# A change to a kernel

A Trainium2 kernel in Tile. Each change is traced through the code before it is run; then its result is given, and at the end why.

## The inputs

From the reference program:

~~~python
D_MODEL = 1024
BATCH = 1
SEQ = 256
DEPTH = 2
N_MEM = 256
POOL_WIDTH = 256
POOL_GROUPS = 4
POOL_GROUP_DIM = POOL_WIDTH // POOL_GROUPS
POOL_WINDOWS = (2, 4, 8, 16)
DA_HEADS = 4
DA_HEAD_DIM = 64
DA_V_DIM = 2 * DA_HEAD_DIM
DA_WIDTH = DA_HEADS * DA_V_DIM
CA_HEADS = 4
CA_HEAD_DIM = 64
CA_WIDTH = CA_HEADS * CA_HEAD_DIM
IN_SPLITS = (POOL_WIDTH, POOL_WIDTH + DA_WIDTH, POOL_WIDTH + 2 * DA_WIDTH, POOL_WIDTH + 3 * DA_WIDTH)
IN_WIDTH = POOL_WIDTH + 3 * DA_WIDTH + CA_WIDTH
N_BRANCH = 3
D_FF = 2816
ROPE_THETA = 500000.0
ROPE_DIM = DA_HEAD_DIM // 4
Q_BLOCK = 128
NORM_EPS = 1e-6
LAMBDA_STD = 0.1
kernel_name = "hybrid_pool_diffattn_memxattn_macaron_encoder"
_drawn_inputs = setup_inputs
def setup_inputs(seed: int = 0) -> dict:
    key = jax.random.key(seed)
    ks = jax.random.split(key, 32)
    f32 = jnp.float32
    def nrm(k, shape, fan_in):
        return jax.random.normal(k, shape, f32) * (fan_in ** -0.5)
    def gain(k, shape):
        return 1.0 + 0.05 * jax.random.normal(k, shape, f32)
    L, D = DEPTH, D_MODEL
    return {
        "x": jax.random.normal(ks[0], (BATCH, SEQ, D), f32),
        "mem": jax.random.normal(ks[1], (BATCH, N_MEM, D), f32),
        "positions": jnp.broadcast_to(jnp.arange(SEQ, dtype=jnp.int32), (BATCH, SEQ)),
        "ffn1_pre_g": gain(ks[2], (L, D)),
        "ffn1_w_up": nrm(ks[3], (L, D, 2 * D_FF), D),
        "ffn1_w_down": nrm(ks[4], (L, D_FF, D), D_FF),
        "ffn1_post_g": gain(ks[5], (L, D)),
        "mix_pre_g": gain(ks[6], (L, D)),
        "w_in": nrm(ks[7], (L, D, IN_WIDTH), D),
        "pool_w": nrm(ks[8], (L, POOL_GROUPS, POOL_GROUP_DIM, POOL_GROUP_DIM), POOL_GROUP_DIM),
        "pool_scale": gain(ks[9], (L, POOL_WIDTH)),
        "da_lambda_q1": LAMBDA_STD * jax.random.normal(ks[10], (L, DA_HEAD_DIM), f32),
        "da_lambda_k1": LAMBDA_STD * jax.random.normal(ks[11], (L, DA_HEAD_DIM), f32),
        "da_lambda_q2": LAMBDA_STD * jax.random.normal(ks[12], (L, DA_HEAD_DIM), f32),
        "da_lambda_k2": LAMBDA_STD * jax.random.normal(ks[13], (L, DA_HEAD_DIM), f32),
        "da_subln_g": gain(ks[14], (L, DA_V_DIM)),
        "mem_norm_g": gain(ks[15], (L, D)),
        "w_mem_kv": nrm(ks[16], (L, D, 2 * CA_WIDTH), D),
        "w_gate": nrm(ks[17], (L, D, N_BRANCH * D), D),
        "b_gate": 0.01 * jax.random.normal(ks[18], (L, N_BRANCH * D), f32),
        "w_br_pool": nrm(ks[19], (L, POOL_WIDTH, D), POOL_WIDTH),
        "w_br_da": nrm(ks[20], (L, DA_WIDTH, D), DA_WIDTH),
        "w_br_ca": nrm(ks[21], (L, CA_WIDTH, D), CA_WIDTH),
        "w_out": nrm(ks[22], (L, D, D), D),
        "mix_post_g": gain(ks[23], (L, D)),
        "ffn2_pre_g": gain(ks[24], (L, D)),
        "ffn2_w_up": nrm(ks[25], (L, D, 2 * D_FF), D),
        "ffn2_w_down": nrm(ks[26], (L, D_FF, D), D_FF),
        "ffn2_post_g": gain(ks[27], (L, D)),
    }
def setup_inputs(seed=0):
    import zlib
    import numpy as np
    out = dict(_drawn_inputs(seed))
    spreads = {}
    factors = {}
    for name, (base, spread) in spreads.items():
        noise = np.random.default_rng([zlib.crc32(name.encode()), seed]).standard_normal(out[name].shape)
        drawn = base * np.exp(spread * noise) if base else spread * noise
        out[name] = __import__('jax').numpy.asarray(drawn.astype(out[name].dtype))
    for name, factor in factors.items():
        out[name] = (out[name] * factor).astype(out[name].dtype)
    return out
~~~

## The kernel

This version passes the check below.

~~~python
import math
from contextlib import ExitStack
import concourse.bass as bass
import concourse.tile as tile
from concourse import mybir
from concourse.masks import make_identity
from concourse._compat import with_exitstack
F32 = mybir.dt.float32
F32R = mybir.dt.float32r
BF16 = mybir.dt.bfloat16
I32 = mybir.dt.int32
AF = mybir.ActivationFunctionType
ALU = mybir.AluOpType
AX = mybir.AxisListType
P = 128
D = 1024
KT = D // P
S = 256
DEPTH = 2
D_FF = 2816
NUP = D_FF // P
NPR = NUP // 2
EPS = 1e-6
MAGIC = 12582912.0
TURN = 6.283185
HEADS = 4
QSCALE = 64 ** -0.5
WARM = 11
FINE = 5
T_DOWN = 26
T_UP = 36
T_ROPE = 13
T_SC = (242, 336)
PLAN = [[(t[0], int(t[1:])) for t in plan.split()] for plan in (
    "u2 d0 u3 d1 u4 d2 u5 d3 u6 d4 u7 d5 u8 d6 u9 d7 u10",
    "s0 d0 u3 d1 u4 d2 g5 d3 d4 u7 d5 u8 d6 u9 d7 u10",
)]
T_KT = (200, 222)
T_DA = (186, 210, 278, 302)
T_PV = (193, 218, 285, 310)
T_LN = (232, 324)
T_CA = (372, 396)
T_CAV = (391, 402)
N_CST = 2 * S + 16 + 80
@with_exitstack
def encoder_kernel(ctx, tc, x_d, xt_d, mem_d, memt_d, pos_d, w_d, gains_d, cols_d, lamv_d, poolw_d, cst_d, out_d):
    nc = tc.nc
    PSUM = bass.MemoryType.PSUM
    const = ctx.enter_context(tc.tile_pool(name="const", bufs=1))
    rawp = ctx.enter_context(tc.tile_pool(name="rawp", bufs=5))
    wts = ctx.enter_context(tc.tile_pool(name="wts", bufs=5))
    xts = ctx.enter_context(tc.tile_pool(name="xts", bufs=2))
    hids = ctx.enter_context(tc.tile_pool(name="hids", bufs=12))
    s4 = ctx.enter_context(tc.tile_pool(name="s4", bufs=2))
    s2 = ctx.enter_context(tc.tile_pool(name="s2", bufs=8))
    gbp = ctx.enter_context(tc.tile_pool(name="gbp", bufs=2))
    small = ctx.enter_context(tc.tile_pool(name="small", bufs=8))
    accp = ctx.enter_context(tc.tile_pool(name="accp", bufs=4, space=PSUM))
    mmp = ctx.enter_context(tc.tile_pool(name="mmp", bufs=2, space=PSUM))
    def acc_bank():
        return accp.tile([P, 512], F32, name="acc")
    def ma_bank():
        return mmp.tile([P, 512], F32, name="ma")
    def mb_bank():
        return mmp.tile([P, 512], F32, name="mb")
    def t2(shape=(P, 512), dt=F32):
        return s2.tile(list(shape), dt, name="s2")
    def sm(n):
        return small.tile([P, n], F32, name="sm")
    x = [const.tile([P, D], F32, name=f"x{c}") for c in range(2)]
    def load_x(c):
        for b in range(2):
            fs = slice(b * 512, (b + 1) * 512)
            nc.sync.dma_start(out=x[c][:, fs], in_=x_d[c * P:(c + 1) * P, fs])
    def gain(row):
        g = gbp.tile([P, D], F32, name="gain")
        nc.sync.dma_start(out=g, in_=gains_d[row].partition_broadcast(P))
        return g
    nxt = [0, 0]
    first_low, first_high = [], []
    raws = []
    fine = [0]
    def load_unit(parts=1):
        raw = rawp.tile([P, 2048], F32, name="raw")
        n = 2048 // parts
        for i in range(parts):
            nc.sync.dma_start(out=raw[:, i * n:(i + 1) * n], in_=w_d[nxt[0]][:, i * n:(i + 1) * n])
        nxt[0] += 1
        raws.append(raw)
    def next_raw():
        if not raws:
            load_unit()
        return raws.pop(0)
    def split_unit(raw, parts):
        h = wts.tile([P, 2048], F32R, name="wh")
        l = wts.tile([P, 2048], F32R, name="wl")
        n = 2048 // parts
        for s in range(parts):
            cs = slice(s * n, (s + 1) * n)
            high = nc.scalar.copy(out=h[:, cs], in_=raw[:, cs])
            low = nc.vector.tensor_tensor(out=l[:, cs], in0=raw[:, cs], in1=h.bitcast(F32)[:, cs], op=ALU.subtract)
            if nxt[1] < 2:
                first_low.append(low)
                first_high.append(high)
        nxt[1] += 1
        return h, l
    def next_unit():
        parts = 4 if fine[0] > 0 else 2
        fine[0] -= 1
        return split_unit(next_raw(), parts)
    mhalf = const.tile([P, 4], F32, name="mhalf")
    nc.gpsimd.memset(mhalf, -0.5)
    ident = const.tile([P, P], F32, name="ident")
    make_identity(nc, ident)
    def issue_after(late, early):
        for i in late:
            tc.add_manual_dep(i.ins, early.ins.name, mybir.DependencyInfo(mybir.DependencyClass.NoSync, mybir.DependencyReason.DATA),
                              reason="issue order")
    def in_order(ins):
        for early, late in zip(ins, ins[1:]):
            issue_after([late], early)
    def rsqrt(v, n, r=None):
        r = sm(n) if r is None else r
        nc.gpsimd.tensor_tensor(out=r, in0=v, in1=mhalf[:, :n], op=ALU.pow)
        return r
    def rstd_of(halves, fold=1.0, between=None, into=None, listed=False):
        s, sq = sm(2), []
        for i, h in enumerate(halves):
            junk = small.tile([P, 512], BF16, name="junk", bufs=2)
            sq.append(nc.scalar.activation(out=junk, in_=h, func=AF.Square, scale=fold / 32.0, accum_out=s[:, i:i + 1]))
        v = sm(1)
        var = nc.vector.tensor_scalar(out=v, in0=s[:, 0:1], scalar1=s[:, 1:2], scalar2=fold * fold * EPS, op0=ALU.add, op1=ALU.add)
        if between:
            between(var)
        r = rsqrt(v, 1, into)
        return (var, sq) if listed else r
    def split(ps, h, l):
        high = nc.scalar.copy(out=h, in_=ps)
        return high, nc.vector.tensor_tensor(out=l, in0=ps, in1=h.bitcast(F32), op=ALU.subtract)
    def halves(t):
        return [t[:, 0:512], t[:, 512:1024]]
    def xt_pair():
        t = xts.tile([P, 2, 2, KT, P], F32R, name="xhl")
        return t[:, 0], t[:, 1], t.rearrange("p s c k t -> p (s c) k t")
    def gained_split(out, src, col):
        high = nc.scalar.activation(out=out[0], in_=src, func=AF.Copy, scale=col)
        return high, nc.vector.scalar_tensor_tensor(out=out[1], in0=src, scalar=col, in1=out[0].bitcast(F32), op0=ALU.mult, op1=ALU.subtract)
    def load_tokens(c, b):
        t = hids.tile([P, 4, P], F32, name="hid")
        nc.sync.dma_start(out=t, in_=xt_d[c][:, b * 512:(b + 1) * 512].rearrange("p (k t) -> p k t", t=P))
        return t
    def first_tokens(c, b, t, xx):
        cols = [3 * DEPTH + 4 * b + k for k in range(4)]
        return [gained_split((xx[0][:, c, 4 * b + k, :], xx[1][:, c, 4 * b + k, :]), t[:, k, :], colt[:, cols[k]:cols[k] + 1]) for k in range(4)]
    def pre_norm(c, src, g, xx, keep):
        xh, xl, _ = xx
        xn = s4.tile([P, D], F32, name="s4")
        def gained(var):
            for b in range(2):
                fs = slice(b * 512, (b + 1) * 512)
                issue_after([nc.vector.tensor_tensor(out=xn[:, fs], in0=src[b], in1=g[:, fs], op=ALU.mult)], var)
        r = rstd_of(src, 1.0, gained)
        for b in range(2):
            fs = slice(b * 512, (b + 1) * 512)
            nc.vector.tensor_scalar(out=xn[:, fs], in0=xn[:, fs], scalar1=r, scalar2=None, op0=ALU.mult)
        def turn():
            tps = []
            for b in range(2):
                ps = mb_bank()
                for k in range(4):
                    i = 4 * b + k
                    tps.append(nc.tensor.transpose(out=ps[:, k * P:(k + 1) * P], in_=xn[:, i * P:(i + 1) * P], identity=ident))
                pv = ps.rearrange("p (k t) -> p k t", t=P)
                split(pv, xh[:, c, b * 4:b * 4 + 4, :], xl[:, c, b * 4:b * 4 + 4, :])
                if keep is not None:
                    keep[c, b] = t2()
                    nc.scalar.copy(out=keep[c, b], in_=ps)
            return tps
        return turn
    def post_norm(c, banks, g, half_step):
        ts = [t2(), t2()]
        def gained(var):
            for b in range(2):
                nc.vector.tensor_tensor(out=ts[b], in0=banks[b], in1=g[:, b * 512:(b + 1) * 512], op=ALU.mult)
        r = rstd_of(banks, 2.0 if half_step else 1.0, gained)
        for b in range(2):
            fs = slice(b * 512, (b + 1) * 512)
            nc.vector.scalar_tensor_tensor(out=x[c][:, fs], in0=ts[b], scalar=r, in1=x[c][:, fs], op0=ALU.mult, op1=ALU.add)
    def mm3(out, pairs, first=True, last=True):
        n = 3 * len(pairs)
        done = []
        i = 0
        for (ah, al), (bh, bl) in pairs:
            for lhsT, rhs in ((ah, bh), (ah, bl), (al, bh)):
                done.append(nc.tensor.matmul(out=out, lhsT=lhsT, rhs=rhs, start=(first and i == 0), stop=(last and i == n - 1)))
                i += 1
        return done
    def kview(w):
        return w[0].rearrange("p (k m) -> p k m", k=KT), w[1].rearrange("p (k m) -> p k m", k=KT)
    def form_a(out, w, ms, xx):
        wh, wl = kview(w)
        return mm3(out, [((wh[:, k, ms], wl[:, k, ms]), (xx[0][:, :, k, :], xx[1][:, :, k, :])) for k in range(KT)])
    def form_a2(out, w, ms, xx):
        wh, wl = kview(w)
        full, low = out, out[:, 0:S]
        for k in range(KT):
            todo = [(full, wh, xx[2][:, :, k, :]), (low, wl, xx[2][:, 0:2, k, :])]
            if k == KT - 1:
                todo.reverse()
            for o, ww, rhs in todo:
                nc.tensor.matmul(out=o, lhsT=ww[:, k, ms], rhs=rhs, start=(k == 0 and o is full), stop=(k == KT - 1 and o is full))
    def form_b(out, w, c, xx):
        wh, wl = kview(w)
        return mm3(out, [((xx[0][:, c, k, :], xx[1][:, c, k, :]), (wh[:, k, :], wl[:, k, :])) for k in range(KT)])
    def half_b(w, i, c, xx):
        wh, wl = (t.rearrange("p (k m) -> p k m", k=4) for t in w)
        return [((xx[0][:, c, 4 * i + k, :], xx[1][:, c, 4 * i + k, :]), (wh[:, k, :], wl[:, k, :])) for k in range(4)]
    def form_b2(out, lo, hi, c, xx):
        return mm3(out, half_b(lo, 0, c, xx) + half_b(hi, 1, c, xx))
    def rows_chunk(c, banks, todo, lhs_of, first, last):
        done = []
        for b in range(2):
            fs = slice(b * 512, (b + 1) * 512)
            for (w, kk) in todo:
                wh = w[0].rearrange("p (k m) -> p k m", k=2)
                wl = w[1].rearrange("p (k m) -> p k m", k=2)
                for k in range(2):
                    ah, al = lhs_of(c, kk, k)
                    for i, (a, ww) in enumerate(((ah, wh), (ah, wl), (al, wh))):
                        done.append(nc.tensor.matmul(
                            out=banks[b], lhsT=a, rhs=ww[:, k, fs],
                            start=(kk == first and k == 0 and i == 0),
                            stop=(kk == last and k == 1 and i == 2),
                        ))
        return done
    def tail(banks, todo, lhs_of, first, last, g_post, half_step, finish, between):
        for c in range(2):
            if banks[c] is None:
                banks[c] = [acc_bank(), acc_bank()]
            done = rows_chunk(c, banks[c], todo, lhs_of, first, last)
            if c == 0:
                between()
            if c == 1 and tps:
                issue_after(tps, done[T_DOWN])
            post_norm(c, banks[c], g_post, half_step)
            tps = finish(c)
        return tps
    def ffn(i, xx, late, kept, g_post, finish, ahead, raw_rstd=None):
        fine[0] = FINE
        hid = {}
        acc = [[None, None], [None, None]]
        def lhs_of(c, kk, k):
            return hid[kk][0][:, c, k, :], hid[kk][1][:, c, k, :]
        pending = []
        def flush(leave=0):
            while len(pending) > leave:
                pending.pop(0)()
        def down(p):
            w = next_unit()
            if p == 0:
                for c in range(2):
                    acc[c] = [acc_bank(), acc_bank()]
            for c in range(2):
                rows_chunk(c, acc[c], [(w, p)], lhs_of, 0, NPR - 1)
                flush(1 - c)
        def turned(hn, c, ps):
            def turn():
                tp = mb_bank()
                n = 2 * len(ps)
                for u in range(n):
                    nc.tensor.transpose(out=tp[:, u * P:(u + 1) * P], in_=hn[:, u * P:(u + 1) * P], identity=ident)
                for j, p in enumerate(ps):
                    if p not in hid:
                        hid[p] = (hids.tile([P, 2, 2, P], F32R, name="hid"), hids.tile([P, 2, 2, P], F32R, name="hid"))
                    tv = tp[:, j * S:(j + 1) * S].rearrange("p (u t) -> p u t", u=2)
                    split(tv, hid[p][0][:, c], hid[p][1][:, c])
            pending.append(turn)
        def swiglu(p, c, ps):
            sg, hn = t2((P, S)), t2((P, S))
            if raw_rstd:
                nc.scalar.activation(out=sg, in_=ps[:, 0:S], func=AF.Silu, scale=raw_rstd[c])
                nc.vector.scalar_tensor_tensor(out=hn, in0=ps[:, S:2 * S], scalar=raw_rstd[c], in1=sg, op0=ALU.mult, op1=ALU.mult)
            else:
                nc.scalar.activation(out=sg, in_=ps[:, 0:S], func=AF.Silu)
                nc.vector.tensor_tensor(out=hn, in0=ps[:, S:2 * S], in1=sg, op=ALU.mult)
            turned(hn, c, [p])
        def up(p, c, ws, bank=ma_bank):
            ps = bank()
            now = form_b2(ps, ws[0], ws[1], c, xx)
            flush()
            swiglu(p, c, ps)
            return now
        def up_both(p):
            ws = (next_unit(), next_unit())
            for c in range(2):
                up(p, c, ws)
        def product(out, at, w, first=True, last=True):
            wv = [t.rearrange("p (k m) -> p k m", k=4) for t in w]
            return mm3(out, [(at(k), (wv[0][:, k, :], wv[1][:, k, :])) for k in range(4)], first, last)
        def tokens(c, b):
            return lambda k: (xx[0][:, c, 4 * b + k, :], xx[1][:, c, 4 * b + k, :])
        def add(out, a, b):
            nc.vector.tensor_tensor(out=out, in0=a, in1=b, op=ALU.add)
        if kept:
            sums = xts.tile([P, 2, 4 * 4, P], F32R, name="xhl")
            def summed(j):
                return lambda k: (sums[:, 0, 4 * j + k, :], sums[:, 1, 4 * j + k, :])
        def token_sums():
            a11, a12, a21, a22 = (kept[c, b] for c in range(2) for b in range(2))
            s1 = t2()
            nc.vector.tensor_tensor(out=s1, in0=a22, in1=a21, op=ALU.subtract)
            nc.vector.tensor_tensor(out=a21, in0=a11, in1=a21, op=ALU.subtract)
            nc.vector.scalar_tensor_tensor(out=a11, in0=s1, scalar=-1.0, in1=a11, op0=ALU.mult, op1=ALU.subtract)
            nc.vector.scalar_tensor_tensor(out=a12, in0=a11, scalar=-1.0, in1=a12, op0=ALU.mult, op1=ALU.subtract)
            for j, t in enumerate((s1, a11, a21, a12)):
                split(t.rearrange("p (k t) -> p k t", t=P), sums[:, 0, 4 * j:4 * j + 4, :], sums[:, 1, 4 * j:4 * j + 4, :])
        def group(p, start):
            def turn(c, value, gate):
                nc.scalar.activation(out=gate, in_=gate, func=AF.Silu)
                nc.vector.scalar_tensor_tensor(out=value, in0=value, scalar=-1.0, in1=gate, op0=ALU.mult, op1=ALU.mult)
                turned(value, c, [p, p + 1])
            if start:
                ws = (next_unit(), next_unit())
                done = up(p, 0, ws, acc_bank)
                w11, w21 = next_raw(), next_raw()
                a, e = ma_bank(), ma_bank()
                done += product(a, tokens(0, 0), split_unit(w11, 2))
                done += product(e, tokens(0, 1), split_unit(w21, 2))
                issue_after(late, done[T_UP])
                s, g0 = t2(), t2()
                nc.scalar.copy(out=s, in_=a)
                add(g0, s, e)
                up(p, 1, ws, acc_bank)
                p += 1
                token_sums()
                w12, w22 = next_raw(), next_raw()
            else:
                w11, w12, w22, w21 = (next_raw() for _ in range(4))
                a = ma_bank()
                product(a, tokens(0, 0), split_unit(w11, 2))
                flush()
                s = t2()
                nc.scalar.copy(out=s, in_=a)
            add(w11, w11, w12)
            d = mb_bank()
            product(d, summed(0), split_unit(w11, 2))
            flush()
            add(w11, w11, w22)
            add(w12, w12, w22)
            b = mb_bank()
            product(b, summed(1), split_unit(w11, 2))
            u2, u3 = t2(), t2()
            add(u2, s, b)
            c = ma_bank()
            product(c, summed(2), split_unit(w12, 2))
            add(u3, u2, c)
            add(u2, u2, d)
            if not start:
                e, g0 = ma_bank(), s
                product(e, tokens(0, 1), split_unit(w21, 2))
                add(g0, s, e)
            v1 = t2()
            add(v1, u3, d)
            add(w21, w21, w11)
            g = ma_bank()
            if start:
                product(g, tokens(1, 1), split_unit(w21, 2))
                add(u3, u3, g)
                turn(1, v1, u3)
            f = mb_bank()
            product(f, summed(3), split_unit(w22, 2))
            add(u2, u2, f)
            turn(0, u2, g0)
            if not start:
                product(g, tokens(1, 1), split_unit(w21, 2))
                add(u3, u3, g)
                turn(1, v1, u3)
        def up_first(p, ws):
            banks = [ma_bank(), ma_bank()]
            for j, w in enumerate(ws):
                for c in range(2):
                    mm3(banks[c], half_b(w, j, c, xx), j == 0, j == 1)
            for c in range(2):
                swiglu(p, c, banks[c])
        if raw_rstd:
            ws = [(next_unit(), next_unit())]
            hs, ls = first_high, first_low
            (ha, la), (hb, lb), (hc, lc), (hd, ld) = (zip(*late[c, b]) for b in range(2) for c in range(2))
            in_order([*ha, *hs[0:4], *hb, *hc, hs[4], hs[5], *hd, *hs[6:8]])
            in_order([*la, *ls[0:4], *lb, *lc, ls[4], ls[5], *ld, *ls[6:8]])
            ws.append((next_unit(), next_unit()))
            for c in range(2):
                rstd_of(halves(x[c]), 1.0, None, raw_rstd[c])
            up_first(0, ws[0])
            for c in range(2):
                up(1, c, ws[1], acc_bank)
        for n, (what, p) in enumerate(PLAN[bool(kept)]):
            if what == "d":
                down(p)
            elif what == "u":
                up_both(p)
            else:
                group(p, what == "s")
            if not kept and n == 5:
                ahead()
        if kept:
            ahead()
        todo = [(next_unit(), p) for p in range(NPR - 3, NPR)]
        return tail(acc, todo, lhs_of, 0, NPR - 1, g_post, True, finish, flush)
    cst = const.tile([P, N_CST], F32, name="cst")
    colt = const.tile([P, DEPTH * 3 + KT + DEPTH * KT], F32, name="colt")
    rst = const.tile([P, 2], F32, name="rst")
    rmem = const.tile([P, 2], F32, name="rmem")
    lamt = const.tile([P, DEPTH * 2], F32, name="lamt")
    lams = const.tile([P, DEPTH * 2], F32, name="lams")
    lamc = const.tile([P, DEPTH], F32, name="lamc")
    gsub = const.tile([P, DEPTH], F32, name="gsub")
    csd = const.tile([P, 2, 16], F32, name="csd")
    snd = const.tile([P, 2, 16], F32, name="snd")
    lam_init = [0.8 - 0.6 * math.exp(-0.3 * l) for l in range(DEPTH)]
    def setup():
        nc.sync.dma_start(out=cst, in_=cst_d)
        lv = t2((P, DEPTH, 2, 2, 64))
        nc.sync.dma_start(out=lv.rearrange("p l i j d -> p (l i j d)"), in_=lamv_d.partition_broadcast(P))
        pos_i = const.tile([P, 2], I32, name="pos_i")
        nc.sync.dma_start(out=pos_i, in_=pos_d)
        prod = t2((P, DEPTH, 2, 64))
        nc.vector.tensor_tensor(out=prod, in0=lv[:, :, :, 0, :], in1=lv[:, :, :, 1, :], op=ALU.mult)
        nc.vector.reduce_sum(out=lams, in_=prod.rearrange("p l i d -> p (l i) d"), axis=AX.X)
        pf = sm(2)
        nc.vector.tensor_copy(out=pf, in_=pos_i)
        inv = cst[:, 2 * S:2 * S + 16].rearrange("p (c f) -> p c f", c=2)
        rc = cst[:, 2 * S + 16:2 * S + 96].rearrange("p (j n) -> p j n", j=5)
        ang = t2((P, 2, 8))
        nc.vector.tensor_tensor(out=ang, in0=inv, in1=pf.unsqueeze(2).broadcast_to([P, 2, 8]), op=ALU.mult)
        angf = ang.rearrange("p c f -> p (c f)")
        pieces = t2((P, 3, 16))
        pb = const.tile([P, 2, 16], BF16, name="pb")
        for i in range(2):
            nc.vector.tensor_copy(out=pb[:, i, :], in_=angf)
            nc.vector.tensor_copy(out=pieces[:, i, :], in_=pb[:, i, :])
            nc.vector.tensor_tensor(out=angf, in0=angf, in1=pieces[:, i, :], op=ALU.subtract)
        nc.vector.tensor_copy(out=pieces[:, 2, :], in_=angf)
        pr = t2((P, 3, 5, 16))
        for i in range(3):
            nc.vector.tensor_tensor(out=pr[:, i], in0=rc, in1=pieces[:, i, :].unsqueeze(1).broadcast_to([P, 5, 16]), op=ALU.mult)
        prf = pr.rearrange("p i j n -> p (i j n)")
        tmp = t2((P, 240))
        def fract(t, tm):
            nc.vector.tensor_scalar(out=tm, in0=t, scalar1=MAGIC, scalar2=None, op0=ALU.add)
            nc.vector.tensor_scalar(out=tm, in0=tm, scalar1=-MAGIC, scalar2=None, op0=ALU.add)
            nc.vector.tensor_tensor(out=t, in0=t, in1=tm, op=ALU.subtract)
        fract(prf, tmp)
        turns = const.tile([P, 32], F32, name="turns")
        nc.vector.reduce_sum(out=turns[:, 0:16], in_=pr.rearrange("p i j n -> p n (i j)"), axis=AX.X)
        fract(turns[:, 0:16], tmp[:, 0:16])
        nc.vector.tensor_scalar(out=turns[:, 16:32], in0=turns[:, 0:16], scalar1=0.25, scalar2=None, op0=ALU.add)
        fract(turns[:, 16:32], tmp[:, 16:32])
        tv = turns.rearrange("p (z c f) -> p z c f", z=2, c=2)
        nc.scalar.activation(out=snd[:, :, 8:16], in_=tv[:, 0], func=AF.Sin, scale=TURN)
        nc.scalar.activation(out=snd[:, :, 0:8], in_=tv[:, 0], func=AF.Sin, scale=-TURN)
        nc.scalar.activation(out=csd[:, :, 0:8], in_=tv[:, 1], func=AF.Sin, scale=TURN)
        nc.vector.tensor_copy(out=csd[:, :, 8:16], in_=csd[:, :, 0:8])
    def preload(func, after):
        t = sm(1)
        i = nc.scalar.activation(out=t, in_=mhalf[:, 0:1], func=func)
        if after is not None:
            issue_after([i], after)
        return i
    def softmax_exp(banks, z):
        mx = sm(4)
        for m, b in enumerate(banks):
            nc.vector.reduce_max(out=mx[:, 2 * m:2 * m + 2], in_=b.rearrange("p (h k) -> p h k", h=2), axis=AX.X)
        nm = sm(4)
        nc.vector.tensor_scalar(out=nm, in0=mx, scalar1=-QSCALE, scalar2=None, op0=ALU.mult)
        es = []
        for m, b in enumerate(banks):
            e = t2((P, 2, S))
            for hh in range(2):
                i = 2 * m + hh
                last_exp[0] = nc.scalar.activation(out=e[:, hh, :], in_=b[:, hh * S:(hh + 1) * S], func=AF.Exp,
                                                   scale=QSCALE, bias=nm[:, i:i + 1], accum_out=z[:, i:i + 1])
            es.append(e)
        return es
    last_exp = [None]
    def lambdas():
        nc.scalar.activation(out=lamt, in_=lams, func=AF.Exp)
        for l in range(DEPTH):
            nc.vector.tensor_scalar(out=lamc[:, l:l + 1], in0=lamt[:, 2 * l:2 * l + 1], scalar1=lamt[:, 2 * l + 1:2 * l + 2],
                                    scalar2=lam_init[l], op0=ALU.subtract, op1=ALU.add)
            g = nc.vector.tensor_scalar(out=gsub[:, l:l + 1], in0=colt[:, l * 3 + 2:l * 3 + 3], scalar1=1.0 - lam_init[l], scalar2=None, op0=ALU.mult)
            issue_after([g], first_low[3])
        nc.vector.tensor_scalar(out=lamc, in0=lamc, scalar1=-1.0, scalar2=None, op0=ALU.mult)
    def transposed(a, ins):
        tp = mb_bank()
        for hh in range(2):
            for kt in range(2):
                i = hh * 2 + kt
                ins.append(nc.tensor.transpose(out=tp[:, i * P:(i + 1) * P], in_=a[:, hh, kt * P:(kt + 1) * P], identity=ident))
        at = t2((P, 2, 2, P))
        nc.scalar.copy(out=at.rearrange("p h k q -> p (h k q)"), in_=tp)
        return at
    def mem_scale():
        for c in range(2):
            m = []
            for b in range(2):
                t = hids.tile([P, 512], F32, name="hid")
                nc.sync.dma_start(out=t, in_=mem_d[c * P:(c + 1) * P, b * 512:(b + 1) * 512])
                m.append(t)
            rstd_of(m, 1.0, None, rmem[:, c:c + 1])
    def mem_gain(l):
        mm = xt_pair()
        for b in range(4):
            t = hids.tile([P, 2, 2, P], F32, name="hid")
            nc.sync.dma_start(out=t, in_=memt_d[:, b * 512:(b + 1) * 512].rearrange("p (k c t) -> p k c t", k=2, c=2))
            for i in range(2):
                k = 2 * b + i
                col = 3 * DEPTH + KT + KT * l + k
                gained_split((mm[0][:, :, k, :], mm[1][:, :, k, :]), t[:, i], colt[:, col:col + 1])
        return mm
    def mix(l, xx, late, mm, finish):
        fine[0] = FINE
        if l == 0:
            lambdas()
        colb = l * 3
        qkT = wts.tile([P, 2, 2, HEADS, P], F32, name="wh")
        qT, kT = qkT[:, 0], qkT[:, 1]
        kv = wts.tile([P, 2048], F32, name="wl")
        v = kv[:, 0:1024].rearrange("p (c m) -> p c m", c=2)
        qc = kv[:, 1024:1536].rearrange("p (t s) -> p t s", t=2)
        kc = kv[:, 1536:2048].rearrange("p (t s) -> p t s", t=2)
        held = rawp.tile([P, 2048], F32, name="raw")
        vc, up, pooled, pw = (held[:, a:b].rearrange("p (t s) -> p t s", t=2) for a, b in ((0, 512), (512, 1056), (1056, 1568), (1568, 1824)))
        nc.sync.dma_start(out=pw, in_=poolw_d[l])
        ws = [next_unit() for _ in range(4)]
        done, wait = [], []
        for c in range(2):
            qk = s4.tile([P, D], F32, name="s4")
            for p in range(2):
                ps = ma_bank()
                now = form_b2(ps, ws[2 * p], ws[2 * p + 1], c, xx)
                done += now
                if c == 0 and p == 1:
                    issue_after(late, done[T_UP])
                issue_after(wait, now[T_ROPE])
                wait = []
                nc.scalar.copy(out=qk[:, p * 512:(p + 1) * 512], in_=ps)
            g = qk.rearrange("p (g d) -> p g d", d=64)
            a = t2((P, 16, 16))
            b = t2((P, 16, 16))
            nc.vector.tensor_tensor(out=a, in0=g[:, :, 0:16], in1=csd[:, c, :].unsqueeze(1).broadcast_to([P, 16, 16]), op=ALU.mult)
            nc.vector.tensor_tensor(out=b[:, :, 0:8], in0=g[:, :, 8:16], in1=snd[:, c, 0:8].unsqueeze(1).broadcast_to([P, 16, 8]), op=ALU.mult)
            nc.vector.tensor_tensor(out=b[:, :, 8:16], in0=g[:, :, 0:8], in1=snd[:, c, 8:16].unsqueeze(1).broadcast_to([P, 16, 8]), op=ALU.mult)
            nc.vector.tensor_tensor(out=g[:, :, 0:16], in0=a, in1=b, op=ALU.add)
            for dst, off in ((qT, 0), (kT, 512)):
                tp = mb_bank()
                for h in range(HEADS):
                    wait.append(nc.tensor.transpose(out=tp[:, h * P:(h + 1) * P], in_=qk[:, off + h * P:off + (h + 1) * P], identity=ident))
                nc.scalar.copy(out=dst[:, c], in_=tp.rearrange("p (h t) -> p h t", h=HEADS))
        ws = [next_unit() for _ in range(2)]
        fill, placed = [], []
        def place(at):
            placed.append((at, []))
            return placed[-1][1]
        for c in range(2):
            ps = ma_bank()
            now = form_b2(ps, ws[0], ws[1], c, xx)
            fill += now
            issue_after(wait, now[T_ROPE])
            wait = []
            nc.scalar.copy(out=v[:, c, :], in_=ps)
        w = next_unit()
        ps = ma_bank()
        for t in range(2):
            fill += form_a(ps[:, t * S:(t + 1) * S], w, slice(t * P, (t + 1) * P), xx)
        nc.vector.memset(up[:, :, 0:8], 0.0)
        nc.vector.memset(up[:, :, S + 8:S + 16], 0.0)
        nc.scalar.copy(out=up[:, :, 8:S + 8], in_=ps.rearrange("p (t s) -> p t s", t=2))
        w = next_unit()
        ps = ma_bank()
        for t in range(2):
            fill += form_a(ps[:, t * S:(t + 1) * S], w, slice(t * P, (t + 1) * P), xx)
        nc.scalar.copy(out=qc.rearrange("p t s -> p (t s)"), in_=ps)
        def da_scores(c, ins):
            scores = [(acc_bank(), acc_bank()) for _ in range(2)]
            for h in range(HEADS):
                for m in range(2):
                    rs = slice(64 * m, 64 * m + 64)
                    ins.append(nc.tensor.matmul(out=scores[h // 2][m][:, h % 2 * S:(h % 2 + 1) * S], lhsT=qT[rs, c, h, :], rhs=kT[rs, :, h, :],
                                                start=True, stop=True))
            return scores
        def da(c, scores):
            for hp in range(2):
                z = sm(4)
                e0, e1 = softmax_exp(scores[hp], z)
                if hp == 0:
                    ob = acc_bank()
                r = sm(4)
                nc.vector.reciprocal(out=r, in_=z)
                nr = sm(2)
                nc.vector.tensor_scalar(out=nr, in0=r[:, 2:4], scalar1=lamc[:, l:l + 1], scalar2=None, op0=ALU.mult)
                for hh in range(2):
                    nc.vector.tensor_scalar(out=e0[:, hh, :], in0=e0[:, hh, :], scalar1=r[:, hh:hh + 1], scalar2=None, op0=ALU.mult)
                    nc.vector.scalar_tensor_tensor(out=e0[:, hh, :], in0=e1[:, hh, :], scalar=nr[:, hh:hh + 1], in1=e0[:, hh, :],
                                                   op0=ALU.mult, op1=ALU.add)
                at = transposed(e0, place(T_DA[2 * c + hp]))
                pv = place(T_PV[2 * c + hp])
                for hh in range(2):
                    h = 2 * hp + hh
                    for kt in range(2):
                        pv.append(nc.tensor.matmul(out=ob[:, h * P:(h + 1) * P], lhsT=at[:, hh, kt, :], rhs=v[:, kt, h * P:(h + 1) * P],
                                                   start=(kt == 0), stop=(kt == 1)))
            return ob
        def da_norm(c, ob):
            ss = sm(4)
            for h in range(HEADS):
                junk = small.tile([P, 512], BF16, name="junk", bufs=2)
                nc.scalar.activation(out=junk[:, 0:P], in_=ob[:, h * P:(h + 1) * P], func=AF.Square, scale=P ** -0.5, accum_out=ss[:, h:h + 1])
            vv = sm(4)
            nc.vector.tensor_scalar(out=vv, in0=ss, scalar1=EPS, scalar2=None, op0=ALU.add)
            r = rsqrt(vv, 4)
            on = t2((P, HEADS, P))
            nc.vector.tensor_tensor(out=on, in0=ob.rearrange("p (h e) -> p h e", h=HEADS), in1=r.unsqueeze(2).broadcast_to([P, HEADS, P]), op=ALU.mult)
            tp = mb_bank()
            ln = place(T_LN[c])
            for h in range(HEADS):
                ln.append(nc.tensor.transpose(out=tp[:, h * P:(h + 1) * P], in_=on[:, h, :], identity=ident))
            tv = tp.rearrange("p (h q) -> p h q", h=HEADS)
            nc.scalar.activation(out=yh[:, c, 2:6, :], in_=tv, func=AF.Copy, scale=gsub[:, l:l + 1])
            nc.vector.scalar_tensor_tensor(out=yl[:, c, 2:6, :], in0=tv, scalar=gsub[:, l:l + 1], in1=yh.bitcast(F32)[:, c, 2:6, :],
                                           op0=ALU.mult, op1=ALU.subtract)
        ob = da(0, da_scores(0, []))
        ws = [next_unit() for _ in range(2)]
        for c in range(2):
            ps = ma_bank()
            fill += form_b2(ps, ws[0], ws[1], c, mm)
            wait = place(T_KT[c])
            kt = pooled[:, c, :].rearrange("p (t d) -> p t d", t=2)
            nc.scalar.activation(out=kt.rearrange("p t d -> p (t d)"), in_=ps[:, 0:S], func=AF.Copy, scale=rmem[:, c:c + 1])
            nc.vector.tensor_scalar(out=vc[:, c, :], in0=ps[:, S:2 * S], scalar1=rmem[:, c:c + 1], scalar2=None, op0=ALU.mult)
            tp = mb_bank()
            for t in range(2):
                wait.append(nc.tensor.transpose(out=tp[:, t * P:(t + 1) * P], in_=kt[:, t, :], identity=ident))
            nc.scalar.copy(out=kc[:, :, c * P:(c + 1) * P], in_=tp[:, 0:S].rearrange("p (t j) -> p t j", t=2))
        yh, yl, _ = xt_pair()
        da_norm(0, ob)
        da_norm(1, da(1, da_scores(1, place(T_SC[0]))))
        scores, sc = [(acc_bank(), acc_bank()) for _ in range(2)], place(T_SC[1])
        for c in range(2):
            cs = slice(c * P, (c + 1) * P)
            for t in range(2):
                for m in range(2):
                    rs = slice(64 * m, 64 * m + 64)
                    sc.append(nc.tensor.matmul(out=scores[c][m][:, t * S:(t + 1) * S], lhsT=qc[rs, t, cs], rhs=kc[rs, t, :], start=True, stop=True))
        for c in range(2):
            z = sm(4)
            es = softmax_exp(scores[c], z)
            r = sm(4)
            nc.vector.reciprocal(out=r, in_=z)
            yb = acc_bank()
            for m in range(2):
                for t in range(2):
                    i = 2 * m + t
                    nc.vector.tensor_scalar(out=es[m][:, t, :], in0=es[m][:, t, :], scalar1=r[:, i:i + 1], scalar2=None, op0=ALU.mult)
                pt = transposed(es[m], place(T_CA[c]))
                pv = place(T_CAV[c])
                for t in range(2):
                    hs = slice((2 * t + m) * 64, (2 * t + m) * 64 + 64)
                    for kt in range(2):
                        pv.append(nc.tensor.matmul(out=yb[64 * m:64 * m + 64, t * P:(t + 1) * P], lhsT=vc[:, kt, hs], rhs=pt[:, t, kt, :],
                                                   start=(kt == 0), stop=(kt == 1)))
            split(yb[:, 0:256].rearrange("p (t q) -> p t q", t=2), yh[:, c, 6:8, :], yl[:, c, 6:8, :])
        rcnt = cst[:, 0:2 * S].rearrange("p (t s) -> p t s", t=2)
        W = S + 16
        pa = s4.tile([P, 2, W], F32, name="s4")
        pb = s4.tile([P, 2, W], F32, name="s4")
        nc.vector.tensor_tensor(out=pa[:, :, 1:W], in0=up[:, :, 0:W - 1], in1=up[:, :, 1:W], op=ALU.add)
        lo, hi = slice(0, 64), slice(64, 128)
        cen = slice(8, 8 + S)
        nc.vector.tensor_tensor(out=pooled[lo, 0, :], in0=pa[lo, 0, cen], in1=rcnt[lo, 0, :], op=ALU.mult)
        nc.vector.tensor_tensor(out=pb[:, :, 2:W - 1], in0=pa[:, :, 1:W - 2], in1=pa[:, :, 3:W], op=ALU.add)
        nc.vector.tensor_tensor(out=pooled[hi, 0, :], in0=pb[hi, 0, cen], in1=rcnt[hi, 0, :], op=ALU.mult)
        nc.vector.tensor_tensor(out=pa[:, 1, 4:W - 3], in0=pb[:, 1, 2:W - 5], in1=pb[:, 1, 6:W - 1], op=ALU.add)
        nc.vector.tensor_tensor(out=pooled[lo, 1, :], in0=pa[lo, 1, cen], in1=rcnt[lo, 1, :], op=ALU.mult)
        nc.vector.tensor_tensor(out=pb[hi, 1, 8:W - 7], in0=pa[hi, 1, 4:W - 11], in1=pa[hi, 1, 12:W - 3], op=ALU.add)
        nc.vector.tensor_tensor(out=pooled[hi, 1, :], in0=pb[hi, 1, cen], in1=rcnt[hi, 1, :], op=ALU.mult)
        nc.vector.tensor_tensor(out=pooled, in0=pooled, in1=up[:, :, cen], op=ALU.subtract)
        ps = mb_bank()
        for t in range(2):
            nc.tensor.matmul(out=ps[:, t * S:(t + 1) * S], lhsT=pw[:, t, :], rhs=pooled[:, t, :], start=True, stop=True)
        for t in range(2):
            sc = colt[:, colb + t:colb + t + 1]
            pv = ps[:, t * S:(t + 1) * S].rearrange("p (c s) -> p c s", c=2)
            nc.scalar.activation(out=yh[:, :, t, :], in_=pv, func=AF.Copy, scale=sc)
            nc.vector.scalar_tensor_tensor(out=yl[:, :, t, :], in0=pv, scalar=sc, in1=yh.bitcast(F32)[:, :, t, :],
                                           op0=ALU.mult, op1=ALU.subtract)
        gates = {}
        for br in range(3):
            bias = gain(l * 10 + 7 + br)
            for b in range(2):
                lo, hi = next_unit(), next_unit()
                for c in range(2):
                    ps = ma_bank()
                    fill += form_b2(ps, lo, hi, c, xx)
                    gt = hids.tile([P, 512], F32, name="hid")
                    nc.vector.tensor_tensor(out=gt, in0=ps, in1=bias[:, b * 512:(b + 1) * 512], op=ALU.add)
                    gates[br, b, c] = gt
        for at, ins in placed:
            issue_after(ins, fill[at])
        for b in range(2):
            for c in range(2):
                for br in range(3):
                    gt = gates[br, b, c]
                    sg = nc.scalar.activation(out=gt, in_=gt, func=AF.Sigmoid)
                    issue_after([sg], last_exp[0])
        preload(AF.Silu, sg)
        mg = xt_pair()
        turns = []
        ws = [(next_unit(), next_unit()) for _ in range(2)]
        spans = [(0, 2), (2, 6), (6, 8)]
        def merged(b, c):
            banks = [ma_bank(), mb_bank(), acc_bank()]
            wv = [tuple(t.rearrange("p (k m) -> p k m", k=4) for t in w) for w in ws[b]]
            for i, (k0, k1) in enumerate(spans):
                mm3(banks[i], [((yh[:, c, k, :], yl[:, c, k, :]), (wv[k // 4][0][:, k % 4, :], wv[k // 4][1][:, k % 4, :]))
                               for k in range(k0, k1)])
            if len(turns) > 1:
                turns.pop(0)()
            ts = [gates[br, b, c] for br in range(3)]
            for br in range(3):
                nc.vector.tensor_tensor(out=ts[br], in0=banks[br], in1=ts[br], op=ALU.mult)
                if br == 1:
                    nc.vector.tensor_tensor(out=ts[0], in0=ts[0], in1=ts[1], op=ALU.add)
            nc.vector.tensor_tensor(out=ts[0], in0=ts[0], in1=ts[2], op=ALU.add)
            def turn():
                tp = mb_bank()
                for k in range(4):
                    nc.tensor.transpose(out=tp[:, k * P:(k + 1) * P], in_=ts[0][:, k * P:(k + 1) * P], identity=ident)
                tv = tp.rearrange("p (k t) -> p k t", k=4)
                split(tv, mg[0][:, c, 4 * b:4 * b + 4, :], mg[1][:, c, 4 * b:4 * b + 4, :])
            turns.append(turn)
        for c in range(2):
            for b in range(2):
                merged(b, c)
        turns.pop(0)()
        def lhs_of(c, kk, k):
            return mg[0][:, c, 2 * kk + k, :], mg[1][:, c, 2 * kk + k, :]
        g_post = gain(l * 10 + 4)
        todo = [(next_unit(), i) for i in range(4)]
        return tail([None, None], todo, lhs_of, 0, 3, g_post, False, finish, turns.pop(0))
    stages = []
    for l in range(DEPTH):
        stages += [("ffn", l, 0), ("mix", l, 2), ("ffn", l, 5)]
    preload(AF.Silu, None)
    cur = xt_pair()
    xt = {(0, 0): load_tokens(0, 0)}
    nc.sync.dma_start(out=colt, in_=cols_d)
    load_unit(4)
    xt[1, 0] = load_tokens(1, 0)
    xt[0, 1] = load_tokens(0, 1)
    load_unit(4)
    xt[1, 1] = load_tokens(1, 1)
    load_unit(2)
    for c in range(2):
        load_x(c)
    warm = s2.tile([P, 512], BF16, name="s2")
    nc.vector.memset(warm, 0.0)
    wb = acc_bank()
    for _ in range(WARM):
        nc.tensor.matmul(out=wb, lhsT=warm[:, 0:P], rhs=warm, start=True, stop=True)
    late = {cb: first_tokens(*cb, xt[cb], cur) for cb in ((0, 0), (1, 0), (0, 1), (1, 1))}
    kept = None
    for i, (kind, l, row) in enumerate(stages):
        nx = {}
        def finish(c):
            if i + 1 == len(stages):
                for b in range(2):
                    fs = slice(b * 512, (b + 1) * 512)
                    nc.sync.dma_start(out=out_d[c * P:(c + 1) * P, fs], in_=x[c][:, fs])
                return []
            if c == 0:
                nx["xx"] = xt_pair()
                nx["kept"] = {} if stages[i + 1][0] == "ffn" else None
                nx["g"] = gain(stages[i + 1][1] * 10 + stages[i + 1][2])
            return pre_norm(c, halves(x[c]), nx["g"], nx["xx"], nx["kept"])()
        if kind == "ffn":
            def ahead():
                if i == 0:
                    setup()
                    mem_scale()
                if row == 0:
                    nx["mem"] = mem_gain(l)
            late = ffn(i, cur, late, kept, gain(l * 10 + row + 1), finish, ahead, [rst[:, c:c + 1] for c in range(2)] if i == 0 else None)
        else:
            late = mix(l, cur, late, mem, finish)
        cur, mem, kept = nx.get("xx"), nx.get("mem"), nx.get("kept")
def _constants(np):
    c = np.zeros((P, N_CST), np.float32)
    pos = np.arange(S)
    for gi, w in enumerate((2, 4, 8, 16)):
        cnt = np.clip(pos + w // 2, 0, S) - np.clip(pos - w // 2, 0, S)
        rows = slice(64 * (gi % 2), 64 * (gi % 2) + 64)
        cols = slice((gi // 2) * S, (gi // 2 + 1) * S)
        c[rows, cols] = (1.0 / cnt).astype(np.float32)
    inv = 500000.0 ** (-np.arange(0, 16, 2) / 16.0)
    c[:, 2 * S:2 * S + 16] = np.tile(inv.astype(np.float32), 2)
    num = 0x28BE60DB9391054A7F09D5F47D4D377
    bits = 124
    rest = num
    for j in range(5):
        top = rest.bit_length()
        sh = max(top - 12, 0)
        piece = rest >> sh
        c[:, 2 * S + 16 + 16 * j:2 * S + 32 + 16 * j] = np.float32(math.ldexp(piece, sh - bits))
        rest -= piece << sh
    return c
def _pack(a, np):
    L = DEPTH
    units = []
    def cols(w, idx):
        units.append(np.ascontiguousarray(w[:, idx].reshape(KT, P, 256).transpose(1, 0, 2)).reshape(P, 2048))
    def block(w, half, col):
        units.append(np.ascontiguousarray(w[512 * half:512 * half + 512, col:col + 512].reshape(4, P, 512).transpose(1, 0, 2)).reshape(P, 2048))
    def wide(w, idx):
        both = w[:, idx]
        for half in range(2):
            block(both, half, 0)
    def rows(w, j):
        units.append(np.ascontiguousarray(w[256 * j:256 * (j + 1)].reshape(2, P, D).transpose(1, 0, 2)).reshape(P, 2048))
    def ffn(up, down, first):
        def pair(p):
            wide(up, np.r_[256 * p:256 * p + 256, D_FF + 256 * p:D_FF + 256 * p + 256])
        if first:
            pair(0)
            pair(1)
        for what, p in PLAN[not first]:
            if what == "d":
                rows(down, p)
            elif what == "u":
                pair(p)
            else:
                gate = 256 * p + 256 * (what == "s")
                value = D_FF + gate
                order = [(0, gate), (0, value), (1, value), (1, gate)]
                if what == "s":
                    pair(p)
                    order.insert(1, order.pop())
                for half, col in order:
                    block(up, half, col)
        for p in range(NPR - 3, NPR):
            rows(down, p)
    for l in range(L):
        ffn(a["ffn1_w_up"][l], a["ffn1_w_down"][l], l == 0)
        wi = a["w_in"][l]
        for s in (256, 768, 1280):
            wide(wi, slice(s, s + 512))
        for s in (0, 1792):
            cols(wi, slice(s, s + 256))
        wide(a["w_mem_kv"][l], slice(0, 512))
        for i in range(6):
            wide(a["w_gate"][l], slice(512 * i, 512 * i + 512))
        br = np.concatenate([a["w_br_pool"][l], a["w_br_da"][l], a["w_br_ca"][l]], axis=0)
        for i in range(2):
            wide(br, slice(512 * i, 512 * i + 512))
        for j in range(4):
            rows(a["w_out"][l], j)
        ffn(a["ffn2_w_up"][l], a["ffn2_w_down"][l], False)
    return np.stack(units)
def kernel(**inputs):
    import numpy as np
    import concourse.bacc as bacc
    from concourse.bass_utils import run_bass_kernel_spmd
    a = {k: np.asarray(v) for k, v in inputs.items()}
    L = DEPTH
    norms = ("ffn1_pre_g", "ffn1_post_g", "mix_pre_g", "mem_norm_g", "mix_post_g", "ffn2_pre_g", "ffn2_post_g")
    gains = np.concatenate([np.concatenate([np.stack([a[n][l] for n in norms]), a["b_gate"][l].reshape(3, D)]) for l in range(L)])
    cols = []
    for l in range(L):
        cols += [a["pool_scale"][l].reshape(2, P), a["da_subln_g"][l].reshape(1, P)]
    cols += [g.reshape(KT, P) for g in (a["ffn1_pre_g"][0], *a["mem_norm_g"])]
    cols = np.ascontiguousarray(np.concatenate(cols, axis=0).T)
    lamv = np.concatenate([a[n][l] for l in range(L) for n in ("da_lambda_q1", "da_lambda_k1", "da_lambda_q2", "da_lambda_k2")])
    poolw = np.zeros((L, P, 2, P), np.float32)
    for g in range(4):
        r = slice(64 * (g % 2), 64 * (g % 2) + 64)
        poolw[:, r, g // 2, r] = a["pool_w"][:, g]
    arrays = {
        "x": np.ascontiguousarray(a["x"][0]),
        "xt": np.ascontiguousarray(a["x"][0].reshape(2, P, KT, P).transpose(0, 3, 2, 1)).reshape(2, P, D),
        "mem": np.ascontiguousarray(a["mem"][0]),
        "memt": np.ascontiguousarray(a["mem"][0].reshape(S, KT, P).transpose(2, 1, 0)).reshape(P, KT * S),
        "pos": np.ascontiguousarray(a["positions"].reshape(2, P).T),
        "w": _pack(a, np),
        "gains": gains,
        "cols": cols,
        "lamv": lamv,
        "poolw": poolw,
        "cst": _constants(np),
    }
    nc = bacc.Bacc("TRN2", target_bir_lowering=False, num_devices=1, dynamic_dma_scratch_size=1024)
    args = [nc.dram_tensor(f"in_{n}", v.shape, mybir.dt.from_np(v.dtype), kind="ExternalInput").ap() for n, v in arrays.items()]
    out = nc.dram_tensor("out", (S, D), F32, kind="ExternalOutput").ap()
    with tile.TileContext(nc) as tc:
        encoder_kernel(tc, *args, out)
    r = run_bass_kernel_spmd(nc, [{f"in_{n}": v for n, v in arrays.items()}], core_ids=[0])
    return np.asarray(r.results[0]["out"]).reshape(1, S, D)
~~~

## The check

Each version is built for the chip and then run in the instruction-level simulator with its race detector on. The run must end, and the outputs must be finite and agree with the reference within bounds. A version can fail by a data race, a semaphore race, a deadlock, NaN or inf, wrong values, a read of memory that it has not written, or a refusal by the build. The simulator fills memory that was never written with NaN and refuses most reads of bytes that still belong to an earlier tile. Tile gives a tile its slot at its first write; tiles of one tag take their slots in the order in which the code first writes them, while other ready work may be reordered; a deadlock over slots is found when the kernel is built.

## Change 1, to the kernel above

~~~diff
--- before.py
+++ after.py
@@ -33,7 +33,7 @@
 T_SC = (242, 336)
 PLAN = [[(t[0], int(t[1:])) for t in plan.split()] for plan in (
     "u2 d0 u3 d1 u4 d2 u5 d3 u6 d4 u7 d5 u8 d6 u9 d7 u10",
-    "s0 d0 u3 d1 u4 d2 g5 d3 d4 u7 d5 u8 d6 u9 d7 u10",
+    "s0 d0 u3 d1 u4 d2 g5 d3 d4 u7 d5 u8 d6 g9 d7",
 )]
 T_KT = (200, 222)
 T_DA = (186, 210, 278, 302)
@@ -52,7 +52,7 @@
     xts = ctx.enter_context(tc.tile_pool(name="xts", bufs=2))
     hids = ctx.enter_context(tc.tile_pool(name="hids", bufs=12))
     s4 = ctx.enter_context(tc.tile_pool(name="s4", bufs=2))
-    s2 = ctx.enter_context(tc.tile_pool(name="s2", bufs=8))
+    s2 = ctx.enter_context(tc.tile_pool(name="s2", bufs=7))
     gbp = ctx.enter_context(tc.tile_pool(name="gbp", bufs=2))
     small = ctx.enter_context(tc.tile_pool(name="small", bufs=8))
     accp = ctx.enter_context(tc.tile_pool(name="accp", bufs=4, space=PSUM))
@@ -91,13 +91,17 @@
         if not raws:
             load_unit()
         return raws.pop(0)
-    def split_unit(raw, parts):
+    def split_unit(raw, parts, added=False):
         h = wts.tile([P, 2048], F32R, name="wh")
         l = wts.tile([P, 2048], F32R, name="wl")
         n = 2048 // parts
         for s in range(parts):
             cs = slice(s * n, (s + 1) * n)
             high = nc.scalar.copy(out=h[:, cs], in_=raw[:, cs])
+            if added:
+                nc.scalar.activation(out=l[:, cs], in_=h.bitcast(F32)[:, cs], func=AF.Copy, scale=-1.0)
+                nc.gpsimd.dma_start(out=l[:, cs], in_=raw.bitcast(F32R)[:, cs], accum_op=ALU.add)
+                continue
             low = nc.vector.tensor_tensor(out=l[:, cs], in0=raw[:, cs], in1=h.bitcast(F32)[:, cs], op=ALU.subtract)
             if nxt[1] < 2:
                 first_low.append(low)
@@ -256,7 +260,7 @@
             while len(pending) > leave:
                 pending.pop(0)()
         def down(p):
-            w = next_unit()
+            w = split_unit(next_raw(), 2, True) if kept else next_unit()
             if p == 0:
                 for c in range(2):
                     acc[c] = [acc_bank(), acc_bank()]
@@ -897,7 +901,7 @@
         "poolw": poolw,
         "cst": _constants(np),
     }
-    nc = bacc.Bacc("TRN2", target_bir_lowering=False, num_devices=1, dynamic_dma_scratch_size=1024)
+    nc = bacc.Bacc("TRN2", target_bir_lowering=False, num_devices=1, dynamic_dma_scratch_size=2048)
     args = [nc.dram_tensor(f"in_{n}", v.shape, mybir.dt.from_np(v.dtype), kind="ExternalInput").ap() for n, v in arrays.items()]
     out = nc.dram_tensor("out", (S, D), F32, kind="ExternalOutput").ap()
     with tile.TileContext(nc) as tc:
~~~

### Trace

1. Hunks in order.
- `PLAN[1]`: `u9 d7 u10` becomes `g9 d7`. It touches stages with `kept`, `_pack`, tags `s2`, `raw`, `hid`, banks `ma`, `mb`.
- `s2` pool: `bufs` 8 to 7. It touches every `t2()` tile and `warm`.
- `split_unit` gains `added`: ScalarE writes `-h` into `l`, then a GpSimd DMA accumulates `raw.bitcast(F32R)` into `l`.
- `down(p)` uses `added=True` when `kept` is non-empty.
- `dynamic_dma_scratch_size` 1024 to 2048.

2. Plan coverage. `group(9, False)` calls `turned(value, c, [p, p + 1])`, producing `hid[9]` and `hid[10]`. `_pack` uses gate = 2304, columns 2304..2816, and value = 5120, columns 5120..5632, the full width 2·D_FF. The order (0,gate), (0,value), (1,value), (1,gate) matches `w11, w12, w22, w21`. Both sides read `PLAN`, so unit counts agree. The two turns are flushed in `d7` (`flush(1 - c)`), before the tail reads them.

3. `hid` slots (12). At g9, `hid[7]` and `hid[8]` are live: 4 tiles. The d7 flush adds 4, giving 8. `ahead()` with `mem_gain` passes 4 tiles through, one or more at a time; 8 + 4 = 12 fits even with none released.

4. `raw` slots (5). g9 takes four raws at once, as g5 does. `d6`'s raw is released after its own copy and DMA, which need only `wh`/`wl` slots freed by u8 matmuls. No cycle forms here.

5. `s2` with 7 slots, start group `s0`. Four `keep` tiles are live from `pre_norm`. First writes then come in code order: `sg0`, `hn0` (up c=0), `s`, `g0`, `sg1`, `hn1`, `s1`, `u2`, `u3`, `v1`.
- keep×4 + `sg0` + `hn0` = 6. `sg0` is released after the multiply into `hn0`.
- `s` and `g0` take two slots: keep×4, `hn0`, `s`, `g0` = 7. Full.
- `s` stays live until `add(u2, s, b)`; `g0` until `turn(0, u2, g0)`. Both come after `token_sums`.
- `hn0` is read by its turn, issued by `flush()` inside `up(p, 1, ...)`. That turn needs an `mb` bank and `hids` slots, no `s2` tile, so `hn0` is released. Live: 6.
- `sg1` takes the seventh slot: keep×4, `s`, `g0`, `sg1`.
- `hn1` needs an eighth. `nc.vector.tensor_tensor(out=hn, in0=ps[:, S:2 * S], in1=sg, op=ALU.mult)` is both the first write of `hn1` and the last read of `sg1`, so `sg1` cannot free its slot first.

6. Can another tile be released ahead of `hn1`? The keeps are a11, a12, a21, a22. `a22` is read only by `tensor_tensor(out=s1, in0=a22, in1=a21)`, the first write of `s1`. `s1` carries tag `s2` and is first written after `hn1` in code order, so it waits behind `hn1`. `a21` is overwritten only after that read. `a11` is rewritten from `s1`, and `a12` from the new `a11`. All four keeps therefore hang on `s1`. `s` hangs on `b`, the product of `summed(1)`, which comes from `token_sums`. `g0` hangs on `turn(0, u2, g0)`, later still. The cycle is: `hn1` waits for a slot; every slot holder waits on `hn1` itself or on `s1`; `s1` waits behind `hn1` and needs a slot too.

7. Check against the passing constant. With 8 slots, `hn1` takes the eighth and `sg1` is released (7 live). `s1` takes a slot (8), and `a22` is released. The peak is exactly 8, which agrees with `bufs=8` in the passing version. Tile sizes do not help: `sg` is [P, 256] but occupies a whole slot of the tag. Even with the write order relaxed, the state keep×4, `s`, `g0`, `sg1` leaves no slot for `s1`.

8. Which stages reach this? `nx["kept"]` is a dict when the next stage is an ffn. Stage 2 (layer 0 ffn2), stage 3 and stage 5 all start with `s0`. The dict holds four entries by then, so `PLAN[True]` applies. The first occurrence is stage 2.

9. Other `s2` users with 7 slots. In `group(5, False)` the keeps are gone: `s`, `u2`, `u3`, `v1` plus at most two pending values make 6. In `setup`, `lv`, `prod`, `ang`, `pieces`, `pr`, `tmp` make 6, with `lv` and `prod` released early. In `da`, `e0`, `e1`, `at` per head pair release without a later `s2` tile beyond `at`; the `issue_after` placements could tighten this but are not needed for the finding.

10. The accumulate DMA. The Trainium skill, DMA: Bandwidth & Descriptors, states that accumulate is allowed only from GpSimd, that a float32r source is read as float32, and that a float32r destination always casts, also GpSimd only. The engine is therefore the legal one. Whether the builder accepts cast together with accumulate, the Trainium skill does not say. Bytes of `l[:, cs]` are first written by the ScalarE negation under the same name, and `h[:, cs]` by the copy before it. Tile tracks the read-after-write between them and the matmul's wait on the DMA. The value is raw − h, the same as the subtraction. The skipped `first_low` append matters only for `nxt[1] < 2`, in stage 0, where `kept` is None.

11. Descriptor space. Each DMA moves [128, 1024] fp32, 4 KiB per partition. Whether a scratch of 2048 holds its descriptors depends on builder lines that are not printed. No finding rests on it.

12. SBUF. One `s2` slot less frees 2048 bytes per partition, and the scratch grows by 1024. If the scratch size is bytes per partition, the net is 1024 bytes less than the passing version, so space is not the refusal.

13. Weighing. The slot cycle of steps 5 and 6 is certain on every schedule and is found when the kernel is built, before any simulated access. A builder refusal of the float32r accumulate DMA would come earlier, at tracing, but no printed rule forbids it, so it is only possible. The forecast is a deadlock over the `s2` slots at `hn1` in the first `s0` group.

Verdict before the run: it deadlocks (chance of passing: 4 in 100).

### Result

The version deadlocked.

~~~text
DeadlockException: Deadlock detected!
Tile gain_4820 (needed by I-4821, InstDMACopy from kernel.py::77) is waiting for a slot of tag 'gain' (without tag= or offset=, a tile's tag is its name) of pool 'gbp' (bufs=2); all of that tag's slots are held by gain_3335, gain_4703.
Tile s2_3470 (needed by I-3472, InstTensorTensor from kernel.py::289) is waiting for a slot of tag 's2' (without tag= or offset=, a tile's tag is its name) of pool 's2' (bufs=7); all of that tag's slots are held by s2_3227, s2_3236, s2_3324, s2_3333, s2_3433, s2_3434, s2_3469.
Tile wh_3609 (needed by I-3611, InstTensorCopy from kernel.py::100) is waiting for a slot of tag 'wh' (without tag= or offset=, a tile's tag is its name) of pool 'wts' (bufs=5); all of that tag's slots are held by wh_3492, wh_3518, wh_3540, wh_3564, wh_3586.
Tile raw_3807 (needed by I-3808, InstDMACopy from kernel.py::87) is waiting for a slot of tag 'raw' (without tag= or offset=, a tile's tag is its name) of pool 'rawp' (bufs=5); all of that tag's slots are held by raw_3607, raw_3667, raw_3679, raw_3756, raw_3795.
If the tiles on a line above must be live at the same time, raise bufs= for their tag or give some of them another tag.
  line 907, in kernel: with tile.TileContext(nc) as tc:
~~~

## Trying a fix

Steps 5 and 6 found this: `s2_3470`, needed by `InstTensorTensor` at line 289, is `hn1`; the seven holders are four keeps, `s`, `g0` and `sg1`. Both `hn1` and `s1` need slots, so each must reuse an operand that is dead after their instruction; `bufs=7` then stays.

~~~diff
--- before.py
+++ after.py
@@ -281,5 +281,5 @@
             pending.append(turn)
         def swiglu(p, c, ps):
-            sg, hn = t2((P, S)), t2((P, S))
+            hn = sg = t2((P, S))
             if raw_rstd:
                 nc.scalar.activation(out=sg, in_=ps[:, 0:S], func=AF.Silu, scale=raw_rstd[c])
@@ -312,5 +312,5 @@
         def token_sums():
             a11, a12, a21, a22 = (kept[c, b] for c in range(2) for b in range(2))
-            s1 = t2()
+            s1 = a22
             nc.vector.tensor_tensor(out=s1, in0=a22, in1=a21, op=ALU.subtract)
             nc.vector.tensor_tensor(out=a21, in0=a11, in1=a21, op=ALU.subtract)
~~~

Four keeps, `s`, `g0` and one gated tile make exactly 7, and `token_sums` takes no further slot before its splits release the keeps. `a22` and `sg` have no later reader of their old values, so values stay. SBUF use is unchanged. The risk is a second fault: the accumulate DMA into float32r, its descriptor space, or its rounding has not yet been tested past tracing. Chance of passing: 66 in 100.

The patched version passed the check.

The pass confirms the `s2` slot fault, and that the accumulate DMA and `g9` are accepted; the patched version was not run on a chip. The patch cures the fault with 7 slots and gives up no part of the change. Neither edit was run alone. "must reuse an operand" is too strong: the message also names a larger `bufs` for the tag, or another tag for some of its tiles. Both would cost SBUF space.

## Why change 1 failed

The deciding rule comes from the message: tiles of one tag that must be live together need as many slots. An instruction that writes one tile and reads another for the last time needs both slots at once, and a later first write of that tag cannot help. In the original kernel the same lines were protected by the eighth slot, which `hn` took so that `sg` could leave and `s1` could enter.

On a chip. The build stops while the instructions are being ordered, so no program exists and nothing reaches a chip.

The trace in hindsight. Steps 5 and 6 decided it, and step 7's peak of 8 holds for the lines as they stood; the two in-place writes bring it to 7.

Step 4 slips: "slots freed by u8 matmuls". With five `wh` slots, `d6` follows u7's two units, `d5` and u8's two, so the first slot it can take is freed by u7's matmuls. The conclusion stands.

Steps 10 and 11 left open questions on unprinted builder lines, and step 12 rested on a guess about the scratch size. The patched version keeps `g9`, the accumulate DMA and the scratch of 2048, so the possible refusal of step 13 is absent and the simulator's values agree. That DMA was not run on a chip.

To carry over. When a change lowers a tag's `bufs`, list the tag's first writes in code order and count live tiles at the peak, counting an instruction's input and output together unless they share one tile. Check whether any holder's release depends on a later tile of the same tag.
